# A change to a kernel

A Trainium2 kernel in raw Bass. Each change is traced through the code before it is run; then its result is given, and at the end why.

## The inputs

From the reference program:

~~~python
D_MODEL = 1024
BATCH = 1
SEQ = 256
DEPTH = 2
N_MIXERS = 2
PLE_DIM = 256
FFN_HIDDEN = ((8 * D_MODEL // 3 + 255) // 256) * 256
DA_HEADS = 8
DA_HEAD_DIM = D_MODEL // (2 * DA_HEADS)
Q_BLOCK = 128
NA_HEADS = 16
NA_HEAD_DIM = D_MODEL // NA_HEADS
GRID_W = 64
NA_KR = 8
NA_KC = 16
NORM_EPS = 1e-6
SUBLN_EPS = 1e-5
N_HEADS = 16
HEAD_DIM = D_MODEL // N_HEADS
HD = N_HEADS * HEAD_DIM
D_FF = ((8 * D_MODEL + 3 * 256 - 1) // (3 * 256)) * 256
BLOCK_Q = 128
N_A = DEPTH // 2
N_B = DEPTH - N_A
EPS = 1e-6
_drawn_inputs = setup_inputs
def setup_inputs(seed=0):
    out = dict(first_inputs(seed))
    for name, value in second_inputs(seed + 1).items():
        if name != "x":
            out[name + "_2"] = value
    return out
def setup_inputs(seed=0):
    import zlib
    import numpy as np
    out = dict(_drawn_inputs(seed))
    spreads = {}
    factors = {'norm_ple': 5.791,
     'da_lambda_k1': 8.0,
     'da_lambda_q2': 8.0,
     'na_b_qkv': 3.836,
     'attn_norm_g_2': 2.789,
     'shared_norm_g_2': 3.397,
     'shared_b_f_2': 5.372,
     'shared_k_norm_g_2': 8.0,
     'fox_q_norm_g_2': 8.0,
     'ple_norm_g_2': 8.0}
    for name, (base, spread) in spreads.items():
        noise = np.random.default_rng([zlib.crc32(name.encode()), seed]).standard_normal(out[name].shape)
        drawn = base * np.exp(spread * noise) if base else spread * noise
        out[name] = __import__('jax').numpy.asarray(drawn.astype(out[name].dtype))
    for name, factor in factors.items():
        out[name] = (out[name] * factor).astype(out[name].dtype)
    return out
~~~

## The kernel

This version passes the check below. Parts that the changes do not touch are left out, as marked.

~~~python
from contextlib import ExitStack
import math
import concourse.bass as bass
from concourse import mybir
F32 = mybir.dt.float32
F32R = mybir.dt.float32r
BF16 = mybir.dt.bfloat16
ALU = mybir.AluOpType
ACT = mybir.ActivationFunctionType
AX_X = mybir.AxisListType.X
P = 128
S = 256
T = S // P
D = 1024
KB = D // P
F = 2816
GC_COLS = 256
NG = F // GC_COLS
PD = 256
HG = 4
L_DA, L_NA, L_SB, L_FX = range(4)
LAYERS = 4
SCALE = 0.125
# ... lines 24 to 28 left out
RING = 6
# ... lines 30 to 37 left out
QK_UNITS, V_UNITS = KB // 2, KB // 4
GROUP_UNITS = QK_UNITS + V_UNITS
U_WO = U_QKV + HG * GROUP_UNITS
# ... lines 41 to 43 left out
U_FFN = U_GU0 + 4
U_DOWN_LAST = U_FFN + 6 * (NG - 1)
U_PROJ = U_DOWN_LAST + 2
U_GATE = U_PROJ + 2
UNITS = U_GATE + KB
G_WO, G_DOWN, G_GATE, GROUPS = 4, 5, 6, 7
def outs(b, L, g):
    if b < 2:
        return GROUPS * L + g
    return (GROUPS - HG // 2) * L + (g // 2 if g < G_WO else g - HG // 2)
def count(labels):
    return {x: n + 1 for n, x in enumerate(labels)}
PE_STEPS = {
    L_DA: [["evacqk"], ["turnqk"], ["scores0"], ["scores1"], [], ["turnp0"], ["pv0", "turnp1"], ["pv1*"], ["turno*"]],
    L_NA: [["evacqk"], ["turnqk"], ["scores0"], ["scores1"], [], ["turnp0"], ["turnp1"], ["pvt*"]],
    L_SB: [["evacqk"], ["turnqk"], ["scores0"], ["scores1"], [], ["turnp0"], ["turnp1"], ["pvt*"]],
    L_FX: [["evacqk"], [], ["turnqk"], ["scores0"], ["scores1"], ["turnp0"], ["turnp1"], ["pvt*"]],
}
ACT_STEPS = {
    L_DA: [["evacqk"], ["turnqk"], [], ["exp0"], ["exp1"], ["turnp0"], ["pv0", "turnp1"], ["pv1*"], ["turno*"]],
    L_NA: [["evacqk"], ["turnqk"], [], ["exp0"], ["exp1"], ["turnp0"], ["turnp1"], ["pvt*"]],
    L_SB: [["evacqk"], ["turnqk"], [], ["exp0"], ["exp1"], ["turnp0"], ["turnp1"], ["pvt*"]],
# ... lines 66 to 76 stand in the diff
V_WAITS = {L_DA: {"pv0": 8, "pv1": 9, "turno": 10}, L_NA: {"pvt": 8}, L_SB: {"pvt": 8}, L_FX: {"pvt": 8}}
def steps(tables, L, s, behind=False):
    found = []
    for j in range(HG)[::-1]:
        r = s - GROUP_UNITS * j - QK_UNITS
        if L == L_FX and j == 0 and r > 0:
            r = r if r == 1 else r - 1 if r > 2 else -1
        if 0 <= r < len(tables[L]) + 2:
# ... lines 85 to 88 left out
            for name in names:
                late = name.endswith("+") or name.endswith("*") and j < HG - 1
                if late == behind:
                    found.append((name.rstrip("+*"), j))
    return found
def keys(L, t):
    return P if L >= L_SB and t == 0 else S
def split_scores(L):
    return L < L_SB
def p_blocks(L, t):
    n = keys(L, t) // P
# ... lines 100 to 105 stand in the diff
def turn_events():
    ev = []
    for L in range(LAYERS):
        for s in range(UNITS):
            for n, first in enumerate((0, U_GU0, U_GATE - 1)):
                if s in (first, first + 1) and (L, n) != (0, 0):
# ... lines 112 to 119 stand in the diff
                    ev += [("p", L, j, t, n) for n in range(len(p_blocks(L, t)) // 4)]
                elif name in ("pv0", "pv1"):
                    ev.append(("pv", L, j, int(name[-1])))
                elif name in ("turno", "pvt"):
                    ev.append(("o", L, j))
            if U_FFN <= s < U_DOWN_LAST and (s - U_FFN) % 6 == 1:
                ev += [("g", L, (s - U_FFN) // 6, t) for t in range(T)]
            if s == U_DOWN_LAST - 1:
                ev += [("g", L, NG - 1, t) for t in range(T)]
    return ev
EV_LIST = turn_events()
EV = {x: n for n, x in enumerate(EV_LIST)}
SPLIT = count([x for x in EV_LIST if x[0] in ("x", "o", "g") or x[0] == "qk" and split_scores(x[1])])
NORMS = [(L, n) for L in range(2) for n in range(3)] + [(1, 3)] + [(L, n) for L in range(2, 4) for n in range(3)]
NORM = count(NORMS)
# ... lines 135 to 138 left out
GAIN_SHARED, GAIN_SUB, GAIN_K, GAIN_Q, GAIN_FINAL, GAIN_ROWS = 96, 104, 105, 106, 107, 115
# ... lines 140 to 162 left out
def build(nc, a, out):
    ctx = ExitStack()
    with ctx:
        def sb(name, shape, dt=F32):
            return ctx.enter_context(nc.sbuf_tensor(name, shape, dt))
        def ps(name, shape):
            return ctx.enter_context(nc.psum_tensor(name, shape, F32))
        def sem(name):
            return ctx.enter_context(nc.semaphore(name))
        raw = sb("raw", [P, RING, 1024])
        whi = sb("whi", [P, RING, 1024], F32R)
        wlo = sb("wlo", [P, RING, 1024], F32R)
        h = sb("h", [P, T, D])
        xhi = sb("xhi", [P, KB, S], F32R)
        xlo = sb("xlo", [P, KB, S], F32R)
# ... lines 178 to 181 left out
        qklo = split_qg
# ... lines 183 to 185 left out
        qkv = sb("qkv", [P, 2, T, 768])
        qkT = sb("qkT", [P, 4, S], F32R)
        z = sb("z", [P, T, 1024])
        aT = sb("aT", [P, T, 1024])
        bias = sb("bias", [P, T, HG, 1024])
        x_t = aT[:, :, :].rearrange("p t c -> p (t c)").rearrange("p (k s) -> p k s", s=S)
        o = sb("o", [P, T, 256])
        nab = sb("nab", [P, 2, 768])
        fin_gain = sb("fin_gain", [P, D])
# ... lines 195 to 203 stand in the diff
        mx = sb("mx", [P, T, 4])
        sums = sb("sums", [P, T, 4])
        rsum = sb("rsum", [P, T, 4])
        lamc = sb("lamc", [P, T, 2])
        ss_o = sb("ss_o", [P, T, 2])
        r_o = sb("r_o", [P, T, 2])
        ss_h = sb("ss_h", [P, T, 8])
        r_h = sb("r_h", [P, T, 8])
# ... lines 212 to 229 left out
        rpb_dram = nc.dram_tensor("rpb_scratch", (120, 2, RPB_ROW), F32, kind="Internal").ap()
        nfc_dram = nc.dram_tensor("nfc_scratch", (16, S), F32, kind="Internal").ap()
        acc = [ps(f"acc{b}", [P, 512]) for b in range(4)]
        sc = ps("sc", [P, 2, 512])
        tb = [ps(f"turn{b}", [P, 512]) for b in range(2)]
        weights_in = [sem(f"weights_in{i}") for i in range(RING)]
        iota_ready, dist_ready = sem("iota_ready"), sem("dist_ready")
        part_in = [sem(f"part_in{i}") for i in range(4)]
        hi_done, lo_done, unit_done = sem("hi_done"), sem("lo_done"), sem("unit_done")
        acc_done = sem("acc_done")
        bank_out = [sem(f"bank_out{b}") for b in range(4)]
# ... lines 241 to 246 stand in the diff
        turn_out = [sem(f"turn_out{b}") for b in range(2)]
        x_in, nab_in = [sem(f"x_in{t}") for t in range(T)], [sem(f"nab_in{i}") for i in range(2)]
        x_t_in, x_t_hi, x_t_lo = [sem(f"x_t_in{b}") for b in range(QK_UNITS)], sem("x_t_hi"), sem("x_t_lo")
        gains_in, side_in, misc_in = sem("gains_in"), sem("side_in"), sem("misc_in")
        side_hi, side_lo, lam_loaded = sem("side_hi"), sem("side_lo"), sem("lam_loaded")
        gains_ready = sem("gains_ready")
        consts, zero_ready = sem("consts"), sem("zero_ready")
        scaled_ready = sem("scaled_ready")
        ss_ready, rstd_ready, fin_ready = sem("ss_ready"), sem("rstd_ready"), sem("fin_ready")
        scores_done, z_ready, mx_ready, e_ready = (sem("scores_done"), sem("z_ready"), sem("mx_ready"),
                                                   sem("e_ready"))
        p_ready = sem("p_ready")
        a_ready, sp_ready, arg_ready = sem("a_ready"), sem("sp_ready"), sem("arg_ready")
        so_ready, ro_ready = sem("so_ready"), sem("ro_ready")
        rpb_load, rpb_store = sem("rpb_load"), sem("rpb_store")
        bias_ready, rpb_in = sem("bias_ready"), sem("rpb_in")
        sq_ready, sh_ready, rh_ready = sem("sq_ready"), sem("sh_ready"), sem("rh_ready")
        lam_dot, lam_exp = sem("lam_dot"), sem("lam_exp")
        wf_g, wf_hi, wf_ready = sem("wf_g"), sem("wf_hi"), sem("wf_ready")
        f_ready, f_sp, nfc_ready, nfc_store, nfc_load = (sem("f_ready"), sem("f_sp"), sem("nfc_ready"),
                                                         sem("nfc_store"), [sem(f"nfc_load{j}") for j in range(HG)])
        act_link, dve_link, pool_link = sem("act_link"), sem("dve_link"), sem("pool_link")
        out_stored = sem("out_stored")
        def acc_wait(eng, L, g, b, last):
            jobs = HG + HG // 2
            if g < HG:
                done, own = g + (g + b // 2) // 2 + 1, b % 2 == 0
            else:
                done, own = jobs + 3 * (g - HG) + b + 1, b < 3
            if own:
                eng.wait_ge(acc_done, (jobs + 3 * (GROUPS - HG)) * L + done)
            else:
                eng.wait_ge(unit_done, UNITS * L + last + 1)
        def wait_out(eng, e):
            eng.wait_ge(turn_out[e % 2], e // 2 + 1)
        def rs(L, n, t):
# ... lines 283 to 296 left out
        def _(sp):
# ... lines 298 to 317 left out
            def gu_parts(L, u, b, c0):
                gate, up, at = gate_up(L)
                dst = raw[:, u % RING, :].rearrange("p (k s c) -> p s k c", k=2, s=2)
                parts = []
                for sx, (w, off) in enumerate(((gate, 0), (up, at))):
                    src = w[2 * b * P:(2 * b + 2) * P, bass.ds(c0 + off, GC_COLS)]
                    parts.append((dst[:, sx], src.rearrange("(k p) c -> p k c", p=P), 1))
                return parts
            for L in range(LAYERS):
                base = UNITS * L
                v_w = v_cols[L]
                for s in range(U_QKV, U_WO):
# ... lines 330 to 341 left out
                    else:
                        w, at = v_w
                        kb, c = 2 * (b - QK_UNITS) + V_UNITS * 2 * (j % 2), at + j // 2 * 512
# ... lines 345 to 355 left out
                with sp.Fori(0, NG - 1) as i:
# ... lines 357 to 359 left out
                    for b in range(2):
                        u = base + U_FFN + 4 + b
                        src = down_w[L].rearrange("(g k p) c -> g k p c", k=2, p=P)[bass.ds(i, 1), b]
                        load(u, [(raw[:, u % RING, :], src.rearrange("g p c -> p (g c)"), 2)], i)
                def proj_parts(u, half):
                    dst = raw[:, u % RING, :].rearrange("p (k c) -> p k c", k=2)
# ... lines 366 to 382 left out
        def _(pool):
            links = [0]
            def link(ins):
                links[0] += 1
                ins.then_inc(pool_link, 1)
                pool.wait_ge(pool_link, links[0])
# ... lines 389 to 395 left out
            def alibi(j):
                pool.wait_ge(dist_ready, T)
                for blk in range(2):
                    slope = 2.0 ** -(2 * j + blk + 1)
                    for t in range(T):
                        for par in range(2):
                            at = par * 512 + blk * 256
                            last = pool.tensor_scalar(bias[:, t, j, at:at + S], dist[:, t, :], -slope, 1.0 / SCALE,
# ... lines 404 to 436 left out
            def load_nab(j):
                src = a["na_b_qkv"].rearrange("a (s c) -> a s c", s=3)[:, :, j * 256:j * 256 + 256]
# ... lines 439 to 461 left out
            def rpb_gather(t, r2, j):
                for par in range(2):
                    src = bass.AP(tensor=rpb_dram.tensor,
                                  offset=((4 * j + par) * 15 + 7 - 2 * t - r2) * RPB_ROW + 15 - 63,
                                  ap=[[1, 64], [2 * 15 * RPB_ROW, 2], [1, 256]])
                    dst = bias[64 * r2:64 * r2 + 64, t, j, par * 512:par * 512 + 512]
                    pool.dma_start(dst.rearrange("p (x c) -> p x c", x=2), src).then_inc(rpb_in, 16)
            def rpb_window(t, j):
                for par in range(2):
                    b = bias[:, t, j, par * 512:par * 512 + 512].rearrange("p (r c) -> p r c", c=64)
                    last = pool.tensor_tensor(b, b, window[:, ::-1].unsqueeze(1).to_broadcast([P, 8, 64]), ALU.add)
                return last
            alibi(0)
            for L in range(LAYERS):
# ... lines 476 to 506 left out
                if L == L_DA:
# ... lines 508 to 510 left out
                    for n, (t, j) in enumerate(pieces):
# ... lines 512 to 515 left out
                        last = rpb_window(t, j)
# ... lines 517 to 521 left out
        def _(act):
            links = [0]
            def link(ins):
                links[0] += 1
                ins.then_inc(act_link, 1)
                act.wait_ge(act_link, links[0])
# ... lines 528 to 533 left out
            def split(u, parts, turns=0):
                act.wait_ge(weights_in[u % RING], turns * 32 + landed(u))
                if not isinstance(turns, int) or u >= RING:
                    act.wait_ge(unit_done, turns * 6 + (u - RING + 1))
                for c0, c1, g in parts:
                    scale = 1.0 if g is None else gain[:, g:g + 1]
                    ins = act.activation(whi[:, u % RING, c0:c1], raw[:, u % RING, c0:c1], ACT.Copy, scale=scale)
                ins.then_inc(hi_done, 1)
            def split_first(u):
                for k in range(2):
                    g = GAIN_MIX[0] + 2 * u + k
                    act.wait_ge(part_in[2 * u + k], 16)
                    act.activation(whi[:, u, 512 * k:512 * k + 512], raw[:, u, 512 * k:512 * k + 512], ACT.Copy,
                                   scale=gain[:, g:g + 1]).then_inc(hi_done, 1)
# ... lines 548 to 560 left out
            def turn_x(L, n, quarters):
                for q in quarters:
                    hf, t = halves(q)
                    e = EV[("x", L, n, q)]
                    act.wait_ge(turned, e + 1)
                    act.activation(xhi[:, 4 * hf:4 * hf + 4, t * P:(t + 1) * P],
                                   tb[e % 2][:, :].rearrange("p (k c) -> p k c", k=4), ACT.Copy).then_inc(turn_hi, 1)
            def attention(L, name, j):
                t = int(name[-1]) if name[-1] in "01" else 0
                B = j % 2
# ... lines 571 to 577 stand in the diff
                            acc_wait(act, L, j, t, GROUP_UNITS * j + QK_UNITS - 1)
                            act.activation(nab[:, t, 0:512], acc[t][:, :], ACT.Square).then_inc(sq_ready, 1)
                        return
                    act.wait_ge(rstd_ready, NORM[(L, 0)])
                    for t in range(T):
# ... lines 583 to 588 stand in the diff
                    for t in range(T):
                        e = EV[("qk", L, j, t)]
                        act.wait_ge(turned, e + 1)
                        src = tb[e % 2][:, :].rearrange("p (k c) -> p k c", k=4)
                        dst = qkT[:, :, t * P:(t + 1) * P]
                        if split_scores(L):
                            act.activation(dst, src, ACT.Copy).then_inc(turn_hi, 1)
                            continue
                        dst = qk32[:, :, t * P:(t + 1) * P]
                        if L == L_FX:
                            act.activation(dst[:, 0:2], src[:, 0:2], ACT.Copy, scale=gain[:, GAIN_Q:GAIN_Q + 1])
                            ins = act.activation(dst[:, 2:4], src[:, 2:4], ACT.Copy,
                                                 scale=gain[:, GAIN_K:GAIN_K + 1])
                        else:
                            ins = act.activation(dst, src, ACT.Copy)
                        ins.then_inc(turn_out[e % 2], 1)
                elif name.startswith("exp"):
                    if L == L_SB:
# ... lines 607 to 609 left out
                        act.activation(zt, zt, ACT.Sigmoid).then_inc(sp_ready, 1)
                    else:
# ... lines 612 to 615 left out
                        for x in range(4):
                            ins = act.activation(zt[:, x, :], zt[:, x, :], ACT.Exp, bias=mx[:, t, x:x + 1],
                                                 scale=-1.0, accum_out=sums[:, t, x:x + 1])
                        ins.then_inc(e_ready, 1)
                elif name.startswith("turnp"):
                    e = EV[("p", L, j, t, 0)]
                    act.wait_ge(turned, e + 1)
                    dst = aT[:, t, 0:512]
                    if kk == P:
                        dst = aT[:, t, :].rearrange("p (x k c) -> p x k c", k=2, c=P)[:, :, 0, :]
# ... lines 626 to 658 left out
            for L in range(LAYERS):
# ... lines 660 to 754 left out
                for q in range(4):
                    hf, t = halves(q)
                    acc_wait(act, L, G_GATE, q, UNITS - 1)
                    act.activation(aT[:, t, hf * 512:hf * 512 + 512], acc[q][:, :], ACT.Sigmoid,
                                   scale=rs(L, 2, t)).then_inc(gate_sig, 1)
# ... lines 760 to 762 left out
        def _(dve):
            links = [0]
            def link(ins):
                links[0] += 1
                ins.then_inc(dve_link, 1)
                dve.wait_ge(dve_link, links[0])
            def split(u, parts, turns=0):
                dve.wait_ge(hi_done, turns * 6 + splits(u))
                for c0, c1, g in parts:
                    w, hi, lo = (x[:, u % RING, c0:c1] for x in (raw, whi, wlo))
                    if g is None:
                        ins = dve.tensor_tensor(lo, w, hi.bitcast(F32), ALU.subtract)
                    else:
                        ins = dve.scalar_tensor_tensor(out=lo, in0=w, scalar=gain[:, g:g + 1],
# ... lines 777 to 799 left out
            def add_to_h(L, g, last, quarters):
                for q in quarters:
                    hf, t = halves(q)
                    acc_wait(dve, L, g, q, last)
                    hq = h[:, t, hf * 512:hf * 512 + 512]
                    dve.tensor_tensor(hq, acc[q][:, :], hq, ALU.add).then_inc(bank_out[q], 1)
            def gated_side(L, quarters):
                for q in quarters:
# ... lines 808 to 811 left out
                    dve.tensor_tensor(aT[:, t, c], aT[:, t, c], z[:, t, c], ALU.mult).then_inc(gated, 1)
                    dve.wait_ge(gated, 4 * L + q + 1)
                    dve.tensor_tensor(h[:, t, c], h[:, t, c], aT[:, t, c], ALU.add).then_inc(bank_out[q], 1)
            def final_scaled():
                for q in range(4):
                    dve.wait_ge(bank_out[q], outs(q, 2, 0))
                for t in range(T):
                    dve.tensor_tensor(aT[:, t, :], h[:, t, :], fin_gain[:, :], ALU.mult).then_inc(scaled_ready, 1)
            def final_norm():
                dve.wait_ge(rstd_ready, NORM[(1, 3)])
                dve.wait_ge(turned, EV[("x", 2, 0, 3)] + 1)
                for t in range(T):
                    dve.scalar_tensor_tensor(out=h[:, t, :], in0=h[:, t, :], scalar=rs(1, 3, t),
                                             in1=fin_gain[:, :], op0=ALU.mult, op1=ALU.mult).then_inc(fin_ready, 1)
            def scores(L, j, t):
                kk = keys(L, t)
                zt = z[:, t, :].rearrange("p (x c) -> p x c", c=S)[:, :, 0:kk]
                src = sc[:, :, :].rearrange("p q (b c) -> p (q b) c", c=S)[:, :, 0:kk]
                if L == L_DA:
                    dve.wait_ge(bias_ready, j + 1)
                elif L in (L_NA, L_SB):
                    dve.wait_ge(bias_ready, HG + T)
                elif L == L_FX:
                    dve.wait_ge(bias_ready, HG + T + j + 1)
# ... lines 836 to 842 stand in the diff
                    add, to, prod = bias[:, t, j, x * S:x * S + kk], zt[:, x, :], src[:, x, :]
                    if L == L_NA:
                        add, to, prod = (y.rearrange("p (r c) -> p r c", c=64) for y in (add, to, prod))
                        add = add[:, :, ::-1]
                    ins = dve.tensor_tensor_reduce(out=to, in0=prod, in1=add, scale=-SCALE, scalar=3e38, op0=ALU.add,
                                                   op1=ALU.min, accum_out=mx[:, t, x:x + 1])
                ins.then_inc(z_ready, 1)
                if L == L_FX:
# ... lines 851 to 853 left out
                    dve.tensor_tensor(mx[:, t, :], mx[:, t, :], fq, ALU.subtract).then_inc(mx_ready, 1)
            def after_exp(L, j, t):
                kk = keys(L, t)
                if L == L_SB:
                    zt = z[:, t, :].rearrange("p (x c) -> p x c", c=S)[:, :, 0:kk]
# ... lines 859 to 870 left out
                if L == L_DA:
                    link(dve.tensor_scalar(lamc[:, t, :], rsum[:, t, 2:4], lam[:, 1:2], None, ALU.mult))
                    for b in range(2):
                        e0, e1 = (z[:, t, q * 512 + b * 256:q * 512 + b * 256 + 256] for q in range(2))
                        link(dve.tensor_scalar(e1, e1, lamc[:, t, b:b + 1], None, ALU.mult))
                        ins = dve.scalar_tensor_tensor(out=e0, in0=e0, scalar=rsum[:, t, b:b + 1], in1=e1,
                                                       op0=ALU.mult, op1=ALU.add)
                    ins.then_inc(a_ready, 1)
                    return
                zt = z[:, t, :].rearrange("p (x c) -> p x c", c=S)[:, :, 0:kk]
                dve.tensor_tensor(zt, zt, rsum[:, t, :].unsqueeze(2).to_broadcast([P, 4, kk]), ALU.mult)\
                    .then_inc(p_ready, 1)
# ... lines 883 to 888 stand in the diff
                    half = name == "evacv"
                    if half and j % 2 == 0:
                        return
                    if L == L_NA and not half:
                        dve.wait_ge(nab_in[B], 16 * (j // 2 + 1))
                        for t in range(T):
                            acc_wait(dve, L, j, t, GROUP_UNITS * j + QK_UNITS - 1)
                            dve.scalar_tensor_tensor(out=qkv[:, B, t, 0:512], in0=acc[t][:, :],
                                                     scalar=rs(L, 0, t), in1=nab[:, B, 0:512], op0=ALU.mult,
                                                     op1=ALU.add).then_inc(bank_out[t], 1)
                    elif half:
                        for t in range(T):
                            acc_wait(dve, L, j, 2 + t, GROUP_UNITS * (j + 1) - 1)
                            dst = qkv[:, :, t, 512:768]
                            src = acc[2 + t][:, :].rearrange("p (x c) -> p x c", x=2)
                            if L == L_NA:
                                dve.scalar_tensor_tensor(out=dst, in0=src, scalar=rs(L, 0, t),
                                                         in1=nab[:, :, 512:768], op0=ALU.mult,
                                                         op1=ALU.add).then_inc(bank_out[2 + t], 1)
                            else:
                                dve.tensor_scalar(dst, src, rs(L, 0, t), None, ALU.mult).then_inc(bank_out[2 + t], 1)
                    if L == L_FX and not half:
                        for t in range(T):
# ... lines 912 to 917 stand in the diff
                        lo_half(("qk", L, j, t), qklo[at], qkT[at],
                                tb[e % 2][:, :].rearrange("p (k c) -> p k c", k=4), e)
                elif name == "headnorm":
                    for t in range(T):
                        dve.wait_ge(rh_ready, 2 * j + t + 1)
                        dve.tensor_tensor(qkv[:, B, t, 0:512].rearrange("p (x c) -> p x c", c=64),
                                          acc[t][:, :].rearrange("p (x c) -> p x c", c=64),
                                          r_h[:, t, :].unsqueeze(2).to_broadcast([P, 8, 64]), ALU.mult)\
                            .then_inc(bank_out[t], 1)
                elif name == "mask":
                    dve.wait_ge(nfc_load[j], 16)
                    src = bias[:, 1, j, :].rearrange("p (x c) -> p x c", c=S)
                    dst = bias[:, 0, j, :].rearrange("p (x c) -> p x c", c=S)
                    m = incl[:, :].unsqueeze(1).to_broadcast([P, 4, P])
                    dve.tensor_tensor(dst[:, :, 0:P], src[:, :, 0:P], m, ALU.add)
                    dve.tensor_tensor(src[:, :, P:S], src[:, :, P:S], m, ALU.add).then_inc(bias_ready, 1)
# ... lines 934 to 939 left out
                elif name.startswith("turnp"):
                    if ("p", L, j, t, 1) in EV:
                        e = EV[("p", L, j, t, 1)]
                        dve.wait_ge(turned, e + 1)
                        dve.tensor_copy(aT[:, t, 512:1024], tb[e % 2][:, :]).then_inc(turn_out[e % 2], 1)
                elif name in ("pv0", "pv1"):
                    e = EV[("pv", L, j, t)]
                    dve.wait_ge(ro_ready, 2 * j + t + 1)
                    dve.tensor_tensor(o[:, t, :].rearrange("p (x c) -> p x c", x=2),
                                      tb[e % 2][:, 0:256].rearrange("p (x c) -> p x c", x=2),
                                      r_o[:, t, :].unsqueeze(2).to_broadcast([P, 2, P]), ALU.mult)\
                        .then_inc(turn_out[e % 2], 1)
                elif name in ("turno", "pvt"):
# ... lines 953 to 958 stand in the diff
                    dve.wait_ge(sig_done, turns * per + (wait_base + t + 1))
                    dve.scalar_tensor_tensor(out=sg, in0=banks[t][:, 256:512], scalar=rs(L, 1, t), in1=sg,
                                             op0=ALU.mult, op1=ALU.mult).then_inc(gmid, 1)
                for t in range(T):
                    sg = aT[:, 0, t * 256:t * 256 + 256]
                    dve.wait_ge(gmid, turns * per + (wait_base + t + 1))
                    dve.scalar_tensor_tensor(out=aT[:, 1, t * 256:t * 256 + 256], in0=banks[t][:, 0:256],
                                             scalar=rs(L, 1, t), in1=sg, op0=ALU.mult, op1=ALU.mult)\
# ... lines 967 to 970 left out
            def split_x(b):
                dve.wait_ge(x_t_hi, b + 1)
                dve.tensor_tensor(xlo[:, 2 * b:2 * b + 2, :], x_t[:, 2 * b:2 * b + 2, :],
                                  xhi[:, 2 * b:2 * b + 2, :].bitcast(F32), ALU.subtract).then_inc(x_t_lo, 1)
# ... lines 975 to 981 left out
            for L in range(LAYERS):
                base = UNITS * L
                for s in range(U_FFN):
                    if s == U_GU0:
                        add_to_h(L, G_WO, U_GU0 - 1, [0, 1])
                        turn_x(L, 1, [0])
                        add_to_h(L, G_WO, U_GU0 - 1, [2])
                        turn_x(L, 1, [1])
                        add_to_h(L, G_WO, U_GU0 - 1, [3])
                    if s == U_GU0 + 1:
                        turn_x(L, 1, halves_at(1))
                    if s == 1 and L:
                        turn_x(L, 0, halves_at(1))
# ... lines 995 to 1000 stand in the diff
                    if (L, s) == (2, U_GU0 - 2):
                        dve.wait_ge(fin_ready, T)
                    if L == L_FX and s == 2:
                        e = EV[("flog", L)]
                        dve.wait_ge(turned, e + 1)
                        dve.tensor_copy(fT, tb[e % 2][0:16, 0:S]).then_inc(turn_out[e % 2], 1)
                    if L == L_FX and s == 3:
                        e = EV[("flogB", L)]
                        dve.wait_ge(rstd_ready, NORM[(L, 0)])
                        dve.wait_ge(turned, e + 1)
                        bp = bf[:, :].rearrange("p (j b q) -> p q j b", q=2, b=2)
                        for t in range(T):
                            for q in range(2):
                                fd = f[:, t, :].rearrange("p (j q b) -> p q j b", q=2, b=2)[:, q]
                                fs = tb[e % 2][:, 16 * t:16 * t + 16].rearrange("p (j q b) -> p q j b", q=2, b=2)[:, q]
                                ins = dve.scalar_tensor_tensor(out=fd, in0=fs, scalar=rs(L, 0, t), in1=bp[:, q],
                                                               op0=ALU.mult, op1=ALU.add)
                        ins.then_inc(turn_out[e % 2], 1)
                    if L == L_FX and s == 5:
                        e = EV[("flogT", L)]
                        dve.wait_ge(turned, e + 1)
                        dve.tensor_copy(fT, tb[e % 2][0:16, 0:S]).then_inc(turn_out[e % 2], 1)
# ... lines 1023 to 1026 left out
                    if L == L_FX and s == 6:
                        e = EV[("fcum", L)]
                        dve.wait_ge(turned, e + 1)
                        ins = dve.tensor_scalar(nfc[:, :, :], tb[e % 2][:, 0:32].rearrange("p (t c) -> p t c", t=T),
                                                SCALE, None, ALU.mult)
                        ins.then_inc(turn_out[e % 2], 1)
# ... lines 1033 to 1060 left out
                    if L == L_SB and s == 8:
                        dst = wfg[:, :, :].rearrange("p k (j q b) -> p q k j b", q=2, b=2)
                        src = wf[:, :, :].rearrange("p k (j b q) -> p q k j b", q=2, b=2)
                        gg = gain[:, GAIN_SHARED:GAIN_SHARED + KB].unsqueeze(2).unsqueeze(3).to_broadcast([P, KB, 4, 2])
                        for q in range(2):
                            ins = dve.tensor_tensor(dst[:, q], src[:, q], gg, ALU.mult)
# ... lines 1067 to 1115 left out
        def _(pe):
            def use(e, turns=0):
                if e >= 2:
                    pe.wait_ge(turn_out[e % 2], turns + e // 2)
# ... lines 1120 to 1125 left out
            def wide_unit(L, s, kb, xh, xl, first, last, g, turns=0):
                u = UNITS * L + s
                ready(u, turns)
                for b in range(4):
                    half, t = halves(b)
# ... lines 1131 to 1138 left out
            def wide_last(L, s, kb, xh, xl, g, behind):
                ready(UNITS * L + s + 1)
                for b in range(4):
                    half, t = halves(b)
                    cols = slice(half * 512, half * 512 + 512)
                    for k in range(2):
# ... lines 1145 to 1147 left out
                        if b == 3:
                            ins.then_inc(unit_done, 1)
                        elif k == 1:
                            ins.then_inc(acc_done, 1)
                        behind(b, k)
            def x_wait(L, n, s, first, t):
                if (L, n) == (0, 0):
                    if s < QK_UNITS and t == 0:
                        pe.wait_ge(x_t_lo, s + 1)
                elif s in (first, first + 2):
                    wait_out(pe, EV[("x", L, n, (2 if s > first else 0) + t)])
            def first_pair(L, n, s, behind):
                wait_out(pe, EV[("x", L, n, 0)])
                for t in range(T):
                    if t:
                        wait_out(pe, EV[("x", L, n, t)])
                    if GROUPS * L and n == 0:
                        pe.wait_ge(bank_out[t], GROUPS * L)
                    for b in range(2):
# ... lines 1167 to 1169 left out
                        for k in range(2):
                            ins = three(acc[t][:, :], xhi[:, 2 * b + k, t * P:(t + 1) * P],
                                        xlo[:, 2 * b + k, t * P:(t + 1) * P], whi[:, u % RING, 512 * k:512 * k + 512],
                                        wlo[:, u % RING, 512 * k:512 * k + 512], b == 0 and k == 0, False)
                        if t == 1:
                            ins.then_inc(unit_done, 1)
                    if t == 0:
                        behind()
            def qkv_unit(L, s):
                u, j, b = UNITS * L + s, s // GROUP_UNITS, s % GROUP_UNITS
# ... lines 1180 to 1185 stand in the diff
                    bank = 2 * half + t
                    x_wait(L, 0, s, 0, t)
                    if first and outs(bank, L, j):
                        pe.wait_ge(bank_out[bank], outs(bank, L, j))
                    for k in range(2):
                        cols = slice(512 * k, 512 * k + 512)
                        if u < 2 and t == 0:
                            pe.wait_ge(lo_done, 2 * u + k + 1)
                        ins = three(acc[bank][:, :], xhi[:, kb + k, t * P:(t + 1) * P],
# ... lines 1195 to 1200 stand in the diff
                u = UNITS * L + s
                ready(u, turns)
                for t in range(T):
                    dst = acc[t][:, :] if s < U_FFN else sc[:, t, :]
                    x_wait(L, 1, s, U_GU0, t)
                    if b == 0 and s >= U_FFN:
                        if isinstance(turns, int) and turns == 0:
                            pe.wait_ge(z_ready, ATT[(L, HG - 1, T - 1)])
# ... lines 1209 to 1217 left out
                ins.then_inc(unit_done, 1)
            def proj_unit(L, s, half):
# ... lines 1220 to 1234 left out
                ins.then_inc(unit_done, 1)
            def turn(e, blocks, width=P):
                for n, src in enumerate(blocks):
                    rows, cols = src.shape[0], src.shape[1]
                    ins = pe.transpose(tb[e % 2][0:cols, n * rows:(n + 1) * rows], src, ident[0:rows, 0:rows])
                ins.then_inc(turned, 1)
            def turn_x(L, n, quarters, h_ready):
                for q in quarters:
                    hf, t = halves(q)
                    e = EV[("x", L, n, q)]
                    use(e)
                    h_ready(q)
                    turn(e, [h[:, t, (4 * hf + k) * P:(4 * hf + k + 1) * P] for k in range(4)])
# ... lines 1248 to 1253 stand in the diff
                        use(e)
                        pe.wait_ge(bank_out[t], GROUPS * L + j + 1)
# ... lines 1256 to 1262 stand in the diff
                    if L and j == 0 and t == 0:
                        pe.wait_ge(proj_out, 4 * L)
                    kk = keys(L, t)
                    tile = slice(t * P, (t + 1) * P)
                    rows = [slice(64 * q, 64 * q + 64) for q in range(2)]
                    for b in range(2):
                        dst = [sc[:, q, b * S:b * S + kk] for q in range(2)]
# ... lines 1270 to 1279 left out
                elif name.startswith("turnp"):
# ... lines 1281 to 1284 left out
                    else:
                        pe.wait_ge(p_ready, SOFT[(L, j, t)] - SOFT[(L_DA, HG - 1, T - 1)])
# ... lines 1287 to 1292 left out
                elif name in ("pv0", "pv1"):
# ... lines 1294 to 1296 left out
                    for kt in range(T):
                        pe.wait_ge(bank_out[2 + kt], outs(2 + kt, L, j) + 1)
# ... lines 1299 to 1332 left out
            def down_unit(L, s, b, g, first, last, turns=0):
                gh, gl = (ohi, olo) if last is not None else (ghi, glo)
                if b == 0:
                    for t in range(T):
                        e = EV[("g", L, g, t)]
                        pe.wait_ge(turn_out[e % 2], turns + (e // 2 + 1))
# ... lines 1339 to 1344 left out
            for L in range(LAYERS):
                def h_start(q, L=L):
                    pe.wait_ge(bank_out[q], outs(q, L, 0))
                def h_ffn(q):
                    pe.wait_ge(bank_out[q], outs(q, L, G_WO + 1))
# ... lines 1350 to 1355 left out
                for s in range(U_FFN):
                    if L == L_FX and s in FORGET:
                        e = EV[(FORGET[s], L)]
                        use(e)
                        if FORGET[s] == "flog":
# ... lines 1361 to 1363 left out
                            for kb in range(KB):
                                ins = three(tb[e % 2][0:16, 0:S], wfhi[:, kb, :], wflo[:, kb, :], xhi[:, kb, :],
                                            xlo[:, kb, :], kb == 0, kb == KB - 1)
                            ins.then_inc(turned, 1)
                        elif FORGET[s] == "flogB":
                            wait_out(pe, EV[("flog", L)])
                            turn(e, [fT[:, t * P:(t + 1) * P] for t in range(T)])
                        elif FORGET[s] == "flogT":
                            pe.wait_ge(f_ready, 1)
                            turn(e, [f2[:, t, :] for t in range(T)])
# ... lines 1374 to 1379 stand in the diff
                        first_pair(L, 0, s, lambda: turn_x(L, 0, halves_at(1), h_start))
                    elif s == U_GU0:
                        first_pair(L, 1, s, lambda: turn_x(L, 1, halves_at(1), h_ffn))
                    elif s == 1 and L or s in (U_GU0 + 1, U_WO + KB - 1):
                        pass
                    elif s < U_WO:
                        qkv_unit(L, s)
                    elif s < U_WO + KB - 2:
                        kb = s - U_WO
                        wait_out(pe, EV[("o", L, kb // 2)])
                        wide_unit(L, s, kb, ohi, olo, kb == 0, False, G_WO)
                    elif s < U_GU0:
                        wait_out(pe, EV[("o", L, HG - 1)])
# ... lines 1393 to 1425 left out
def layouts(inputs):
# ... lines 1427 to 1436 left out
    qk = [inputs[n][0] for n in ('da_w_qkv', 'na_w_qkv', 'sb_w_qkv_2')]
    qk = [(w[:, 0:D], w[:, D:2 * D]) for w in qk] + [(inputs['fox_w_q_2'][0], inputs['shared_w_kvf_2'][:, 0:D])]
# ... lines 1439 to 1458 left out
~~~

## The check

Each version is built for the chip and then run in the instruction-level simulator with its race detector on. The run must end, and the outputs must be finite and agree with the reference within bounds. A version can fail by a data race, a semaphore race, a deadlock, NaN or inf, wrong values, a read of memory that it has not written, or a refusal by the build. The simulator fills memory that was never written with NaN and refuses most reads of bytes that still belong to an earlier tile.

## Change 1, to the kernel above

~~~diff
--- before.py
+++ after.py
@@ -66,11 +66,11 @@
     L_FX: [["evacqk"], [], ["turnqk"], [], ["exp0", "exp1+"], ["turnp0"], ["turnp1"], ["pvt*"]],
 }
 DVE_STEPS = {
-    L_DA: [[], ["turnqk"], ["evacv", "scores0"], ["scores1"], ["post0"], ["post1"], ["pv0", "turnp1"], ["pv1*"],
+    L_DA: [["evacqk"], ["turnqk"], ["evacv", "scores0"], ["scores1"], ["post0"], ["post1"], ["pv0", "turnp1"], ["pv1*"],
            ["turno*"]],
     L_NA: [["evacqk"], ["turnqk"], ["evacv", "scores0"], ["scores1"], ["post0"], ["turnp0", "post1"], ["turnp1"],
            ["pvt*"]],
-    L_SB: [[], [], ["evacv", "scores0"], ["scores1"], ["post0", "post1"], ["turnp0"], ["turnp1"], ["pvt*"]],
+    L_SB: [["evacqk"], [], ["evacv", "scores0"], ["scores1"], ["post0", "post1"], ["turnp0"], ["turnp1"], ["pvt*"]],
     L_FX: [["evacqk"], ["headnorm"], ["evacv"], ["mask", "scores0"], ["scores1", "post0"], ["turnp0", "post1"], ["turnp1"],
            ["pvt*"]],
 }
@@ -100,6 +100,10 @@
     if L == L_DA:
         return [(0, b, k) for b in range(2) for k in range(n)]
     return [(q, b, k) for q in range(2) for b in range(2) for k in range(n)]
+def across(L, j):
+    return L == L_DA or L == L_SB and j > 0
+RS_SLOT = {L_DA: 5, L_SB: 6}
+ACROSS = count([(L, j, b) for L in range(LAYERS) for j in range(HG) for b in range(2) if L == L_DA and across(L, j)])
 FORGET = {2: "flog", 3: "flogB", 5: "flogT", 6: "fcum"}
 def halves_at(r):
     return (2 * r, 2 * r + 1)
@@ -112,8 +116,10 @@
                     ev += [("x", L, n, q) for q in halves_at(s - first)]
             if L == L_FX and s in FORGET:
                 ev.append((FORGET[s], L))
+            if RS_SLOT.get(L) == s:
+                ev.append(("rs", L))
             for name, j in steps(PE_STEPS, L, s) + steps(PE_STEPS, L, s, True):
-                if name == "turnqk":
+                if name == "turnqk" and not across(L, j):
                     ev += [("qk", L, j, t) for t in range(T)]
                 elif name.startswith("turnp"):
                     t = int(name[-1])
@@ -195,9 +201,11 @@
         qk32 = fin_gain[:, :].rearrange("p (k c) -> p k c", k=4)
         ident = sb("ident", [P, P])
         gain = sb("gain", [P, GAIN_ROWS])
-        junk = sb("junk", [P, D], BF16)
+        spare = sb("spare", [P, D // 2])
+        junk, rs_across = spare[:, :].bitcast(BF16), spare[:, 0:S]
         ss = sb("ss", [P, len(NORMS), T])
         v2 = sb("v2", [P, T])
+        rs_scale = sb("rs_scale", [P, T])
         rstd = sb("rstd", [P, len(NORMS), T])
         powm = sb("powm", [P, 8])
         eps_h = sb("eps_h", [P, T])
@@ -241,6 +249,7 @@
         gu_done, gu_out = sem("gu_done"), sem("gu_out")
         sig_done, gmid = sem("sig_done"), sem("gmid")
         gated = sem("gated")
+        qk_hi, qk_lo = sem("qk_hi"), sem("qk_lo")
         proj_out, gate_sig = sem("proj_out"), sem("gate_sig")
         turned = sem("turned")
         turn_hi = sem("turn_hi")
@@ -571,7 +580,12 @@
                 kk = keys(L, t)
                 zt = z[:, t, :].rearrange("p (x c) -> p x c", c=S)[:, :, 0:kk]
                 if name == "evacqk":
-                    if L == L_NA:
+                    if L in (L_DA, L_NA):
+                        return
+                    if across(L, j):
+                        acc_wait(act, L, j, 0, GROUP_UNITS * j + QK_UNITS - 1)
+                        act.activation(qk32[:, 0:2, :], acc[0][:, :].rearrange("p (c s) -> p c s", c=2), ACT.Copy)\
+                            .then_inc(bank_out[0], 1)
                         return
                     if L == L_FX:
                         for t in range(T):
@@ -583,6 +597,14 @@
                         acc_wait(act, L, j, t, GROUP_UNITS * j + QK_UNITS - 1)
                         act.activation(qkv[:, B, t, 0:512], acc[t][:, :], ACT.Copy, scale=rs(L, 0, t))\
                             .then_inc(bank_out[t], 1)
+                elif name == "turnqk" and across(L, j):
+                    if L == L_SB:
+                        return
+                    for b in range(2):
+                        act.wait_ge(bank_out[b], GROUPS * L + j + 1)
+                        act.activation(qkT[:, 2 * b:2 * b + 2, :],
+                                       qkv[:, B, b, 0:512].rearrange("p (c s) -> p c s", c=2), ACT.Copy)\
+                            .then_inc(qk_hi, 1)
                 elif name == "turnqk":
                     if L == 2 and j == 0:
                         act.wait_ge(fin_ready, T)
@@ -836,7 +858,8 @@
                 dve.wait_ge(scores_done, ATT[(L, j, t)])
                 if L == L_SB:
                     m = strict[:, S - kk:S] if t == 0 else strict[:, :]
-                    dve.scalar_tensor_tensor(out=zt, in0=src, scalar=SCALE, in1=m.unsqueeze(1).to_broadcast([P, 4, kk]),
+                    scale = rs_scale[:, t:t + 1] if across(L, j) else SCALE
+                    dve.scalar_tensor_tensor(out=zt, in0=src, scalar=scale, in1=m.unsqueeze(1).to_broadcast([P, 4, kk]),
                                              op0=ALU.mult, op1=ALU.add).then_inc(z_ready, 1)
                     return
                 for x in range(4):
@@ -883,6 +906,10 @@
             def attention(L, name, j):
                 t = int(name[-1]) if name[-1] in "01" else 0
                 B = j % 2
+                if name == "evacqk" and L in (L_DA, L_SB):
+                    if across(L, j) and (L, j) != (L_DA, 0):
+                        qk_scaling(L, j)
+                    return
                 if name in ("evacqk", "evacv"):
                     if L != L_FX or name == "evacv":
                         dve.wait_ge(rstd_ready, NORM[(L, 0)])
@@ -912,6 +939,14 @@
                             dve.wait_ge(sq_ready, 2 * j + t + 1)
                             dve.tensor_reduce(ss_h[:, t, :], nab[:, t, 0:512].rearrange("p (x c) -> p x c", c=64),
                                               AX_X, ALU.add).then_inc(sh_ready, 1)
+                elif name == "turnqk" and across(L, j):
+                    if (L, j) == (L_DA, 0):
+                        qk_scaling(L, j)
+                    for b in range(2):
+                        dve.wait_ge(qk_hi, ACROSS[(L, j, b)])
+                        dve.tensor_tensor(qklo[:, 2 * b:2 * b + 2, :],
+                                          qkv[:, B, b, 0:512].rearrange("p (c s) -> p c s", c=2),
+                                          qkT[:, 2 * b:2 * b + 2, :].bitcast(F32), ALU.subtract).then_inc(qk_lo, 1)
                 elif name == "turnqk":
                     for t in range(T):
                         e, at = EV[("qk", L, j, t)], (slice(None), slice(None), slice(t * P, (t + 1) * P))
@@ -953,6 +988,13 @@
                     e = EV[("o", L, j)]
                     at = (slice(None), slice(2 * j, 2 * j + 2))
                     lo_half(("o", L, j), olo[at], ohi[at], tb[e % 2][:, :].rearrange("p (k c) -> p k c", k=2), e)
+            def qk_scaling(L, j):
+                for b in range(2) if L == L_DA else [1]:
+                    acc_wait(dve, L, j, b, GROUP_UNITS * j + QK_UNITS - 1)
+                    src = acc[b][:, :].rearrange("p (c s) -> p c s", c=2)
+                    by = rs_across.unsqueeze(1).to_broadcast([P, 2, S])
+                    dst = qk32[:, 2:4, :] if L == L_SB else qkv[:, j % 2, b, 0:512].rearrange("p (c s) -> p c s", c=2)
+                    dve.tensor_tensor(dst, src, by, ALU.mult).then_inc(bank_out[b], 1)
             def hidden(L, banks, wait_base, turns=0, per=0):
                 for t in range(T):
                     sg = aT[:, 0, t * 256:t * 256 + 256]
@@ -995,6 +1037,12 @@
                     if (L, s) == (2, 1):
                         dve.wait_ge(misc_in, 16 * 3)
                         final_scaled()
+                    if RS_SLOT.get(L) == s:
+                        e = EV[("rs", L)]
+                        link(dve.tensor_scalar(rs_scale[:, :], rstd[:, NORM[(L, 0)] - 1, :], SCALE, None, ALU.mult))
+                        dve.wait_ge(turned, e + 1)
+                        dve.tensor_copy(rs_across, tb[e % 2][:, 0:S]).then_inc(turn_out[e % 2], 1)
+                        wait_out(dve, e)
                     if (L, s) == (2, 3):
                         dve.wait_ge(rstd_ready, NORM[(2, 0)])
                         final_norm()
@@ -1180,6 +1228,9 @@
                 if u > 1:
                     ready(u)
                 half = b >= QK_UNITS
+                if not half and across(L, j):
+                    across_unit(L, s, j, b)
+                    return
                 kb = 2 * b if not half else 2 * (b - QK_UNITS) + V_UNITS * 2 * (j % 2)
                 first, last = kb == 0, kb == KB - 2
                 for t in range(T):
@@ -1195,6 +1246,25 @@
                                     xlo[:, kb + k, t * P:(t + 1) * P], whi[:, u % RING, cols],
                                     wlo[:, u % RING, cols], first and k == 0, last and k == 1)
                     if last and t == 0:
+                        ins.then_inc(acc_done, 1)
+                ins.then_inc(unit_done, 1)
+            def across_unit(L, s, j, b):
+                u, first, last = UNITS * L + s, b == 0, b == QK_UNITS - 1
+                for bank in range(2):
+                    x_wait(L, 0, s, 0, bank)
+                    if first and outs(bank, L, j):
+                        pe.wait_ge(bank_out[bank], outs(bank, L, j))
+                    for k in range(2):
+                        kb = 2 * b + k
+                        if u < 2 and bank == 0:
+                            pe.wait_ge(lo_done, 2 * u + k + 1)
+                        for c in range(2):
+                            w0, dst = 512 * k + 256 * bank + P * c, acc[bank][:, c * S:(c + 1) * S]
+                            wh, wl = whi[:, u % RING, w0:w0 + P], wlo[:, u % RING, w0:w0 + P]
+                            pe.matmul(dst, wh, xhi[:, kb, :], start=first and k == 0 and c == 0, stop=False)
+                            pe.matmul(dst, wl, xhi[:, kb, :], start=False, stop=False)
+                            ins = pe.matmul(dst, wh, xlo[:, kb, :], start=False, stop=last and k == 1 and c == 1)
+                    if last and bank == 0:
                         ins.then_inc(acc_done, 1)
                 ins.then_inc(unit_done, 1)
             def gu_unit(L, s, b, turns=0):
@@ -1248,6 +1318,8 @@
             def attention(L, name, j):
                 t = int(name[-1]) if name[-1] in "01" else 0
                 B = j % 2
+                if name == "turnqk" and across(L, j):
+                    return
                 if name == "turnqk":
                     for t in range(T):
                         e = EV[("qk", L, j, t)]
@@ -1256,7 +1328,12 @@
                         turn(e, [qkv[:, B, t, k * P:(k + 1) * P] for k in range(4)])
                 elif name.startswith("scores"):
                     for tt in range(T):
-                        wait_out(pe, EV[("qk", L, j, tt)])
+                        if across(L, j) and L == L_DA:
+                            pe.wait_ge(qk_lo, ACROSS[(L, j, tt)])
+                        elif across(L, j):
+                            pe.wait_ge(bank_out[tt], GROUPS * L + j + 1)
+                        else:
+                            wait_out(pe, EV[("qk", L, j, tt)])
                     n = ATT[(L, j, t)] - 1
                     if n:
                         pe.wait_ge(z_ready, n)
@@ -1374,6 +1451,10 @@
                         else:
                             pe.wait_ge(nfc_ready, 1)
                             turn(e, [nfcT[:, t * P:(t + 1) * P] for t in range(T)])
+                    if RS_SLOT.get(L) == s:
+                        use(EV[("rs", L)])
+                        pe.wait_ge(rstd_ready, NORM[(L, 0)])
+                        turn(EV[("rs", L)], [rstd[:, NORM[(L, 0)] - 1, t:t + 1].to_broadcast([P, P]) for t in range(T)])
                     for name, j in steps(PE_STEPS, L, s):
                         attention(L, name, j)
                     if s == 0 and L:
~~~

### Trace

1. Hunks in order.
   - DVE_STEPS: adds `evacqk` at r=0 for L_DA and L_SB.
   - New tables `across`, `RS_SLOT` (DA at s=5, SB at s=6), `ACROSS` (8 entries).
   - turn_events: adds ("rs", L), drops the "qk" events of across groups.
   - Buffers: `spare` [P,512] F32, with `junk` as its BF16 view and `rs_across` as columns 0:256; `rs_scale` [P,T].
   - Semaphores `qk_hi`, `qk_lo`.
   - ACT evacqk/turnqk: SB copies bank 0 into `qk32[:, 0:2]`; DA copies qkv to qkT.
   - DVE scores: `rs_scale` as scalar for SB.
   - DVE evacqk/turnqk and `qk_scaling`: acc banks times `rs_across`.
   - DVE loop: RS slot, reading `rstd` and tb.
   - PE: `across_unit` into acc[0], acc[1]; no turnqk; new scores waits; RS turn of `rstd`.

2. Weights and banks. `w0 = 512 * k + 256 * bank + P * c` gives 0,128 for bank 0 and 256,384 for bank 1 at k=0, and 512..896 at k=1, all inside 1024. Output `acc[bank][:, c*S:(c+1)*S]` is 256 columns, two per bank, 512 fp32, exactly 2 KiB.
   Does c=1 lose its first product? Only k=0, c=0 has `start`, which clears the bank's bits. The first c=1 matmul then finds clear bits and overwrites, and a second start never comes to erase c=0. The Trainium skill's PSUM page names this idiom for disjoint columns. Closed.

3. Destination layout. Bank 0 holds q blocks 0,1, bank 1 holds k blocks 2,3; `qkT[:, 2*b:2*b+2, :]` matches. For SB, q is raw in `qk32[:, 0:2]` and k is scaled by token in `qk32[:, 2:4]`. The query factor comes in at scores as `rs_scale[:, t:t+1]`, which is per query partition and includes SCALE. The algebra holds.

4. RS turn. Source `rstd[:, n, t:t+1].to_broadcast([P, P])` has in[c,i]=rstd[c], so the transpose gives out[i,c]=rstd[c], two blocks of 128 making 256 columns. `tensor_copy(rs_across, tb[..][:, 0:S])` puts the token factors along the free axis on every partition. All fp32; VectorE may read PSUM. Closed.

5. Event counts. For L=0 the (0,0) x events are absent, so ("rs",0) is e=0 and `use` waits for nothing. DVE waits `turned` ≥ 1, increments `turn_out[0]` to 1, then `wait_out` asks 0//2+1=1: met by its own increment. DA loses 8 qk events and gains 1; SB loses 6 and gains 1. `SPLIT` is recomputed from EV_LIST, and "qk" splits only remain for NA. Consumers use EV by name in the printed lines. No deadlock is visible.

6. DA semaphore trips. j=0: DVE `evacqk` at s=4 returns; at s=5 the RS slot precedes `turnqk`, assuming attention steps follow the slot as on PE. `qk_scaling(0,0)` increments bank_out[0], bank_out[1] to 1. ACT waits `GROUPS*L+j+1` = 1, copies, qk_hi goes to 1 and 2. DVE waits ACROSS 1 and 2, qk_lo goes to 1, 2, and PE waits those. j=3: bank_out 4, ACROSS 7, 8. Consistent, no cycle: ACT needs DVE's first half, and DVE's second half needs ACT.

7. Reuse of qkT and qk32. Group j's evacuation requires acc_done from PE unit s=6j+3. PE's scores1 for j-1 fall at s=6j+1, earlier in PE order, and the matmuls complete in program order by the TensorE page. So the old operands are finished. For SB, `fin_gain` under qk32 is released: ACT waited fin_ready in j=0's turnqk, and DVE, which ran `final_norm` at s=3, has since waited for the later `link(...)` of its RS slot at s=6. Closed.

8. `rstd` reads in the DVE slot. The order is: `link(dve.tensor_scalar(rs_scale[:, :], rstd[:, NORM[(L, 0)] - 1, :], ...))`, and only then `dve.wait_ge(turned, e + 1)`. Does anything order this read behind the write of rstd row 0 at L=0?
   - PE has its own `pe.wait_ge(rstd_ready, NORM[(L, 0)])` before the turn, and `turned` would carry that to DVE, but DVE waits for `turned` after the read.
   - DVE's own wait `dve.wait_ge(rstd_ready, NORM[(L, 0)])` sits in `attention` behind the new early return for evacqk of DA, and its first reach is evacv at r=2, s=6. The slot is at s=5.
   - Through ACT: formerly ACT waited `rstd_ready` in DA's evacqk at s=4; now `if L in (L_DA, L_NA): return` precedes that wait. ACT's DA turnqk waits only bank_out, which DVE produces later. DVE's `hi_done` waits in weight splits therefore carry no knowledge of rstd from this path.
   - Through PE: PE first waits rstd_ready at s=5, in the RS turn itself. unit_done or acc_done increments of s ≤ 4 come before it.
   So no printed line orders the L=0 read with the write.

9. Who writes rstd? Those lines are left out. DVE, ACT and PE all wait on `rstd_ready`, and `powm` [P, 8] has the shape of a tensor operand for r_h, whose `rh_ready` DVE waits for after incrementing sh_ready. This points to another engine, most likely Pool, which has its own `link` chain. In that case the read is a cross-engine RAW with no wait.

10. At L=2, s=6, the same read follows `dve.wait_ge(rstd_ready, NORM[(2, 0)])` at (2,3), so it is ordered. The L=0 value of rs_scale is never used, since only SB reads it; values would not suffer, but the detector counts the access. Row 0 may also be unwritten when read on an early schedule.

11. `junk` over `rs_across`. Norm (L,0) squares presumably finish before ss_ready and rstd, and rs_across is written after `turned`. Norm (L,1) needs the WO result, hence all attention reads. Whether the DA sub-norm (`ss_o`) also writes its squares to `junk` between group 0 and group 1 lies in lines left out; if it did, group 1's scaling would read clobbered bytes. Left open.

12. Weighing. The arithmetic, bank and count changes hold. The clear fault is the DVE read of rstd row 0 at L=0, s=5, placed ahead of the only wait that would order it, on every schedule. It yields finite results, so the forecast is a report by the race detector; the doubt is the unseen writer of rstd or an unseen earlier wait.

Verdict before the run: it fails with a data race (chance of passing: 17 in 100).

### Result

The version failed with a data race.

~~~text
RaceCondition: Single-core race (core 0)
READ(rstd) without proper synchronization with prior op WRITE(rstd) which is Pool instruction #20, but this READ is only synchronized with Pool instructions through #10.
Prior Instruction I-781 :  PL TensorTensor wait:S[pool_link]>=3 out=[dt.float32@rstd_set:[[26, 128], [1, 2]]] in=[dt.float32@rstd_set:[[26, 128], [1, 2]], dt.float32@powm_set:[[8, 128], [1, 2]]] op=AluOpType.pow  update:S[rstd_ready]++1
Current Instruction I-2827 : DVE TensorScalarPtr out=[dt.float32@rs_scale_set:[[2, 128], [1, 2]]] in=[dt.float32@rstd_set:[[26, 128], [1, 2]], 0.125] op0=AluOpType.mult reverse0=False op1=AluOpType.bypass reverse1=False apply_transpose=False is_tensor_scalar_addr=False is_scalar_tensor_tensor=False is_tensor_tensor_scan=False negate_second_output=False  update:S[dve_link]++1
~~~

## Trying a fix

Step 8 found this fault, and step 9 the likely writer. The message names Pool instruction #20, I-781, which writes `rstd` and raises `rstd_ready`; DVE's I-2827 fills `rs_scale` while synchronized with Pool only through #10. The DVE slot needs its own wait before that read.

~~~diff
--- before.py
+++ after.py
@@ -1040,4 +1040,5 @@
                     if RS_SLOT.get(L) == s:
                         e = EV[("rs", L)]
+                        dve.wait_ge(rstd_ready, NORM[(L, 0)])
                         link(dve.tensor_scalar(rs_scale[:, :], rstd[:, NORM[(L, 0)] - 1, :], SCALE, None, ALU.mult))
                         dve.wait_ge(turned, e + 1)
~~~

The wait counts the increment that I-781 carries, so the `rstd` row has landed before DVE reads it. It cannot close a new cycle: DVE already waits for `turned` a line later, and PE raises that only after the same `rstd_ready` count. No count or space changes. The remaining doubt is a second fault behind this one, chiefly a left-out write to `junk`, whose bytes `rs_across` shares, during the attention of L_DA. Chance of passing: 74 in 100.

The patched version passed the check.

The run confirms that the added wait closes the race in the simulator with all of change 1 in place; the patched version was not run on a chip. The patch cures the fault: the read now stands behind the count that the write of `rstd` carries. It gives up no part of the change and no rightful overlap. At L=2 the wait repeats one that DVE already made at s=3. The pass also found no fault from the shared bytes of `junk` and `rs_across`.

## Why change 1 failed

The rule is from the Trainium skill's overview: engines run in parallel and synchronize only through semaphores, so a wait on the reading engine protects no read that this engine issued before it. Before the change DVE had no read of `rstd` at s=5 of L=0. Its reads for the attention of L_DA began at evacv, behind `dve.wait_ge(rstd_ready, NORM[(L, 0)])`.

On a chip the race is real, but by the printed lines the L=0 value in `rs_scale` is read by no one: `scores` uses it only for L_SB, after L=2 rewrites it. Harm to results is therefore not shown (not run).

The trace in hindsight. The forecast was right. Step 8 decided it, and it holds. Step 9 inferred Pool as the writer, though the writing lines are left out, and the message confirms it. Step 10 is right that the L=0 value of `rs_scale` is unused. Step 6 assumed the order of slot and attention calls. Step 11 left open whether `junk` is rewritten during the attention of L_DA; the patched version keeps that overlay and passes, so in the simulator the overlay does no harm, though the left-out lines still do not show whether such a write exists.

To carry over. When a change adds a read of another engine's result, or moves or bypasses a wait that ordered one, check that a wait carrying that write stands before the read on the reading engine, not one line after it.
